# A change to a kernel

A Trainium2 kernel in Tile. Each change is traced through the code before it is run; then its result is given, and at the end why.

## The inputs

From the reference program:

~~~python
D_MODEL = 1024
BATCH = 1
SEQ = 2048
DEPTH = 1
D_MIX = D_MODEL
D_CONV = D_MIX // 2
CONV_GROUPS = 8
CONV_GROUP_DIM = D_CONV // CONV_GROUPS
CONV_K_MIX = 3
DN_HEADS = 4
DN_HEAD_DIM = (D_MIX - D_CONV) // DN_HEADS
DN_QK = DN_HEADS * DN_HEAD_DIM
DN_V = DN_HEADS * DN_HEAD_DIM
CONV_K_QKV = 4
CHUNK = 64
FFN_HIDDEN = ((8 * D_MODEL // 3 + 255) // 256) * 256
N_MOD = 6
EPS = 1e-6
P_IN = 3 * D_CONV + 2 * DN_QK + 2 * DN_V + 2 * DN_HEADS
kernel_name = 'hybrid_conv_deltanet_adaln_layer'
_drawn_inputs = setup_inputs
def setup_inputs(seed: int = 0) -> dict:
    key = jax.random.key(seed)
    ks = jax.random.split(key, 20)
    f32 = jnp.float32
    L, D = DEPTH, D_MODEL
    def normal(k, shape, scale):
        return jax.random.normal(k, shape, f32) * scale
    dt = jnp.exp(jax.random.uniform(ks[12], (L, DN_HEADS), f32) * (math.log(0.1) - math.log(0.001)) + math.log(0.001))
    return {
        'x': normal(ks[0], (BATCH, SEQ, D), 1.0),
        'c': normal(ks[1], (BATCH, D), 1.0),
        'w_ada': normal(ks[2], (L, D, N_MOD * D), 0.5 * D ** -0.5),
        'b_ada': normal(ks[3], (L, N_MOD * D), 0.02),
        'w_ada_final': normal(ks[4], (D, 2 * D), 0.5 * D ** -0.5),
        'b_ada_final': normal(ks[5], (2 * D,), 0.02),
        'g_norm_mix': 1.0 + normal(ks[6], (L, D), 0.1),
        'g_norm_ffn': 1.0 + normal(ks[7], (L, D), 0.1),
        'g_norm_final': 1.0 + normal(ks[8], (D,), 0.1),
        'w_in': normal(ks[9], (L, D, P_IN), D ** -0.5),
        'conv_w_mix': normal(ks[10], (L, CONV_K_MIX, D_CONV), CONV_K_MIX ** -0.5),
        'conv_w_qkv': normal(ks[11], (L, CONV_K_QKV, 2 * DN_QK + DN_V), CONV_K_QKV ** -0.5),
        'a_log': jnp.log(jax.random.uniform(ks[13], (L, DN_HEADS), f32, minval=1.0, maxval=16.0)),
        'dt_bias': dt + jnp.log(-jnp.expm1(-dt)),
        'g_conv_out': 1.0 + normal(ks[14], (L, D_CONV), 0.1),
        'g_dn_out': 1.0 + normal(ks[15], (L, DN_HEAD_DIM), 0.1),
        'w_out': normal(ks[16], (L, D_MIX, D), D_MIX ** -0.5),
        'w_gate_up': normal(ks[17], (L, D, 2 * FFN_HIDDEN), D ** -0.5),
        'w_down': normal(ks[18], (L, FFN_HIDDEN, D), FFN_HIDDEN ** -0.5),
    }
def setup_inputs(seed=0):
    import zlib
    import numpy as np
    out = dict(_drawn_inputs(seed))
    spreads = {}
    factors = {'a_log': 11.51,
     'g_conv_out': 3.069,
     'g_dn_out': 4.508,
     'g_norm_ffn': 2.769,
     'dt_bias': 2.739}
    for name, (base, spread) in spreads.items():
        noise = np.random.default_rng([zlib.crc32(name.encode()), seed]).standard_normal(out[name].shape)
        drawn = base * np.exp(spread * noise) if base else spread * noise
        out[name] = jnp.asarray(drawn.astype(out[name].dtype))
    for name, factor in factors.items():
        out[name] = (out[name] * factor).astype(out[name].dtype)
    return out
~~~

## The kernel

This version passes the check below. Parts that the changes do not touch are left out, as marked.

~~~python
from collections import defaultdict, deque
from contextlib import ExitStack
import numpy as np
import concourse.bass as bass
import concourse.bacc as bacc
import concourse.tile as tile
from concourse import mybir
from concourse.bass_utils import run_bass_kernel_spmd
from concourse._compat import with_exitstack
F32 = mybir.dt.float32
F32R = mybir.dt.float32r
AF = mybir.ActivationFunctionType
ALU = mybir.AluOpType
AX = mybir.AxisListType
PSUM = bass.MemoryType.PSUM
DRAM = bass.MemoryType.DRAM
P = 128
D = 1024
S = 2048
KD = D // P
DC = 512
NH = 4
FF = 2816
EPS = 1e-6
BLK = 512
NB = S // BLK
CH = BLK // P
BASE = 32
NBASE = P // BASE
LEVELS = (32,)
NF = FF // P
NCV, NLV, NCHN = 4, 6, 4
Q = 6
PRE = 3
KPS = 0, 2, 3, 1
POLL = -1
HALF = 1024
def constants():
    i = np.arange(P)
    r, c = i[:, None], i[None, :]
    parts = [r == c, r <= c, r > c, r // 64 == c // 64]
    for b in LEVELS:
        parts.append((r // (2 * b) == c // (2 * b)) & (r % (2 * b) < b) & (c % (2 * b) >= b))
    parts.append(r // BASE == np.arange(NBASE)[None, :])
    return np.ascontiguousarray(np.concatenate(parts, axis=1).astype(np.float32))
class Clock:
    AGAIN = {"EngineType.PE": 0.0, "EngineType.Pool": 0.14}
    COST = {"TensorTensor": (0.09, 1.05), "TensorScalarPtr": (0.14, 1.06), "TensorCopy": (0.08, 0.56),
            "Reciprocal": (0.08, 6.4), "TensorReduce": (0.08, 2.0), "StreamTranspose": (0.1, 1.05)}
    def __init__(self):
        self.pe, self.gaps, self.free_at = 0.0, defaultdict(lambda: [[0.0, 1e9]]), {}
        self.touched, self.used = defaultdict(list), defaultdict(float)
        self.slots, self.orders, self.begun = defaultdict(list), defaultdict(list), defaultdict(float)
        self.func, self.fast, self.pinned, self.kept = None, None, False, set()
# ... lines 55 to 70 left out
    def box(ap):
        dims, at = ap.ap, ap.offset
        if bass.MemoryType.DRAM in str(ap.space):
            return 0, 1, at, at + 1 + sum((n - 1) * abs(st) for st, n in dims)
        pitch, size = dims[0]
        p, f = divmod(at, pitch) if pitch else (0, at)
        return p, p + size if pitch else 128, f, f + 1 + sum((n - 1) * abs(st) for st, n in dims[1:])
    def ready(self, ap, write=False, eng=None):
        a, b, c, d = self.box(ap)
        return max([0.0] + [t + (0.2 if x != eng else self.AGAIN.get(eng, 0.1)) for (e, f, g, h), w, t, x in self.touched[ap.name]
                            if (w or write) and a < f and e < b and c < h and g < d])
    def touch(self, ap, write, end, eng):
        a, b, c, d = self.box(ap)
        rows = self.touched[ap.name]
        if write:
            rows[:] = [r for r in rows if not (a <= r[0][0] and r[0][1] <= b and c <= r[0][2] and r[0][3] <= d)]
        rows.append(((a, b, c, d), write, end, eng))
    def place(self, tensor):
        tag = getattr(tensor, "tag", None)
        if tag is None:
            return 0.0
        if tensor.name not in self.free_at:
            row, t = self.slots[tag], self.begun[tag]
            if len(row) >= tensor.tag_meta.bufs:
                old = row.pop(next((n for n, x in enumerate(row) if x not in self.kept), 0))
                t = max(t, self.used[old])
            row.append(tensor.name)
            self.free_at[tensor.name] = t
        return self.free_at[tensor.name]
    def next_free(self, name, n):
        tag = next((t for t in self.slots if t.startswith(name + "_")), None)
        row = [x for x in self.slots[tag] if x not in self.kept] if tag else []
        return max(self.used[x] for x in row[:n]) if len(row) >= 4 else 0.0
# ... lines 104 to 165 left out
    def skip(self, t):
        self.pe = max(self.pe, t)
    def order(self, eng, begin, i):
        if self.pinned:
            self.orders[eng].append((begin, len(self.orders[eng]), i))
    def pin(self, tc):
        edge = mybir.DependencyInfo(mybir.DependencyClass.NoSync, mybir.DependencyReason.DATA)
        for rows in self.orders.values():
            rows = [r[2] for r in sorted(rows, key=lambda r: r[:2])]
            for a, b in zip(rows, rows[1:]):
                tc.add_manual_dep(b, a.name, edge, reason="order")
@with_exitstack
def layer_kernel(ctx, tc, x, c, w_ada, b_ada, w_ada_final, b_ada_final, g_norm_mix, g_norm_ffn, g_norm_final,
# ... lines 179 to 182 left out
    w_ada, w_in, w_out, w_gate_up, w_down = w_ada[0], w_in[0], w_out[0], w_gate_up[0], w_down[0]
    mm = nc.tensor.matmul
    g0 = ctx.enter_context(tc.tile_pool(name="g0", bufs=1, side="left"))
    gr = ctx.enter_context(tc.tile_pool(name="gr", bufs=1, side="right"))
    wr = ctx.enter_context(tc.tile_pool(name="wr", bufs=4, side="left"))
    sp = ctx.enter_context(tc.tile_pool(name="sp", bufs=4, side="left"))
    wctx, rctx = ctx.enter_context(ExitStack()), ctx.enter_context(ExitStack())
    wc = wctx.enter_context(tc.tile_pool(name="wc", bufs=4, side="left"))
    dr = ctx.enter_context(tc.tile_pool(name="dr", bufs=1, space=DRAM))
    pd = ctx.enter_context(tc.tile_pool(name="pd", bufs=4, space=PSUM))
    pm = ctx.enter_context(tc.tile_pool(name="pm", bufs=4, space=PSUM))
    def dense_ps():
        return pd.tile([P, 512], F32, name="pd")
    def misc_ps():
        return pm.tile([P, 512], F32, name="pm")
    class Split:
        def __init__(self, ectx, lctx, right, small):
            self.right, self.small = right, small
            self.pr = ectx.enter_context(tc.tile_pool(name="pr", bufs=1, side="right"))
            self.pl = lctx.enter_context(tc.tile_pool(name="pl", bufs=1, side="left"))
            self.ps = lctx.enter_context(tc.tile_pool(name="ps", bufs=1, side="left"))
        def tile(self, shape, dtype, name, **kw):
            pool = self.pr if name in self.right else self.ps if name in self.small else self.pl
            return pool.tile(shape, dtype, name=name, **kw)
    def h4(t):
        return t.rearrange("p (a b) -> p a b", a=4)
    def bc(col, n):
        return col.unsqueeze(2).to_broadcast([P, col.shape[1], n])
    def bm(mat, a):
        return mat.unsqueeze(1).to_broadcast([P, a, mat.shape[1]])
# ... lines 213 to 216 left out
    FIRST_CHAINS = "head_chain", "diagonal_chain", "level_chain", "chunk_chain", "out_chain"
    def spawn(gen, delay=1):
        side.append([gen, delay, gen.__name__ not in FIRST_CHAINS])
        side.sort(key=lambda e: e[2])
    room = {}
    def take(tag, n):
        while room[tag] < n:
            yield POLL
        room[tag] -= n
    def take_now(tag, n):
        while room[tag] < n:
            tick(True)
        room[tag] -= n
    def give(tag, n):
        room[tag] += n
    def due(w, low):
        banks, w = (w[0], w[1:]) if isinstance(w[0], int) else (1, w)
        late, w = (w[0], w[1:]) if isinstance(w[0], float) else (0.3, w)
        return max([clock.next_free("pm", banks + low), *(clock.ready(t) for t in w)]) + late
    def tick(must=False):
# ... lines 237 to 255 left out
    def drain():
        while side:
            tick(True)
    def dmm(*args, **kw):
        mm(*args, **kw)
        count[0] += 1
        if count[0] % (Q // 2 if mixing[0] else Q) == 0:
            tick()
    crow = sp.tile([P, BLK], F32, name="ht", bufs=2)[:KD, :P]
    nc.scalar.dma_start(crow, c.rearrange("o (j p) -> (o j) p", p=P))
    ck = g0.tile([P, (4 + len(LEVELS)) * P + NBASE], F32, name="ck")
# ... lines 267 to 270 left out
    ones_r = g0.tile([P, P], F32R, name="ones_r")
    one = g0.tile([P, 1], F32, name="ss", bufs=4)
# ... lines 273 to 275 left out
    mhalf = g0.tile([P, CH], F32, name="mhalf")
    nc.vector.memset(mhalf, -0.5)
    epsc = g0.tile([P, 1], F32, name="epsc")
    nc.vector.memset(epsc, EPS)
    nc.gpsimd.memset(g0.tile([P, 32], F32, name="pad"), 0.0)
    nc.gpsimd.memset(gr.tile([P, 504], F32, name="pad"), 0.0)
    col = {}
    def columns(name, queue, rows):
        r0, n_all = 0, sum(cnt for _, _, cnt in rows)
        prow = sp.tile([P, BLK], F32, name="ht", bufs=2)[:n_all, :P]
        pc = g0.tile([P, n_all], F32, name=name)
        for n, ap, cnt in rows:
            queue.dma_start(prow[r0:r0 + cnt, :], ap)
            col[n] = pc[:, r0:r0 + cnt]
            r0 += cnt
        return prow, pc
    def turn(prow, pc):
        pt = misc_ps()
        n = pc.shape[1]
        nc.tensor.transpose(pt[:, :n], prow, ident[:n, :n])
        nc.scalar.copy(pc, pt[:, :n])
# ... lines 297 to 303 left out
    cs = g0.tile([P, KD], F32, name="cs")
# ... lines 305 to 307 left out
    lo_engines = deque()
    def raw_w(src, shape, name="wraw"):
        raw = wr.tile(shape, F32, name=name)
        nc.sync.dma_start(raw, src)
        return raw
    def split_w(raw, shape):
        hi = wc.tile(shape, F32R, name="whi")
        nc.scalar.copy(hi, raw)
        lo = wc.tile(shape, F32R, name="wlo")
        (lo_engines.popleft() if lo_engines else nc.vector).tensor_sub(lo, raw, hi.bitcast(F32))
        return hi, lo
    def col_strip(w, c0):
        shape = [P, KD, P]
        return split_w(raw_w(w[:, c0:c0 + P].rearrange("(k p) n -> p k n", p=P), shape), shape)
    def out_strip(n, kp):
        src = w_out[kp * 2 * P:(kp + 1) * 2 * P, n * 512:(n + 1) * 512].rearrange("(k p) n -> p k n", p=P)
        return split_w(raw_w(src, [P, 2, 512]), [P, 2, 512])
    rowv = {}
    def requests():
        for b in range(NB):
            for c0 in (2048, 1536, 2560, 3072):
                for h in range(NH):
                    yield col_strip, w_in, c0 + h * P
            for m in range(4):
                for c0 in (512, 1024, 0):
                    yield col_strip, w_in, c0 + m * P
            for n in range(2):
                for kp in KPS:
                    yield out_strip, n, kp
    reqs, ready, bg = requests(), deque(), deque()
    def fill(n):
        while len(ready) < n:
            r = next(reqs, None)
            if r is None:
                break
            ready.append(r[0](*r[1:]))
            if bg:
                try:
                    next(bg[0])
                except StopIteration:
                    bg.popleft()
    def next_w():
        fill(PRE + 1)
        return ready.popleft()
    def proj(ps, w, hh, hl, ks=range(KD)):
        wh, wl = w
        for k in ks:
            dmm(ps, wh[:, k, :], hh[:, k, :], start=(k == 0), stop=False)
            dmm(ps, wh[:, k, :], hl[:, k, :], start=False, stop=False)
            dmm(ps, wl[:, k, :], hh[:, k, :], start=False, stop=(k == KD - 1))
    temps = [wr, "wraw", 4]
    def temp(dtype=F32):
        return temps[0].tile([P, D], dtype, name=temps[1], bufs=temps[2])
    def mod_gen(w, c0, fin):
        acc = temp()
        clock.kept.add(acc.name)
        for k in range(KD):
            raw = temp()
            nc.sync.dma_start(raw, w[k * P:(k + 1) * P, c0:c0 + D])
            if k == 0:
                nc.vector.tensor_scalar_mul(acc, raw, cs[:, 0:1])
            else:
                nc.vector.scalar_tensor_tensor(acc, raw, cs[:, k:k + 1], acc, op0=ALU.mult, op1=ALU.add)
            yield
        yield from fin(acc)
        clock.kept.discard(acc.name)
    def settled(*tiles):
        yield
        yield
        while clock.pinned and due(tiles, 0) + 2 > clock.pe:
            yield
    def col_sums(acc, n):
        ps = dense_ps()
        for j in range(n):
            mm(ps[:, j * 16:(j + 1) * 16], acc[:, j * P:(j + 1) * P], ones[:, :16], start=True, stop=True)
        return ps[:, :n * 16].rearrange("p (j n) -> p j n", n=16)[:, :, 0]
    def to_col(acc, bias, t, gain=None):
        yield from settled(acc)
        nc.vector.tensor_add(t, col_sums(acc, KD), bias)
        if gain is not None:
            nc.vector.scalar_tensor_tensor(t, t, 1.0, gain, op0=ALU.add, op1=ALU.mult)
    def row_tile(t):
        return lambda ns, ps: nc.scalar.copy(t[:, ns], ps)
    def row_dram(t):
        def put(ns, ps):
            row = sp.tile([P, BLK], F32, name="ht", bufs=2)[0:1, :]
            nc.scalar.copy(row, ps[0:1, :])
            nc.sync.dma_start(t[:, ns], row)
        return put
    def to_row(acc, bias_row, put):
        brow = temp()[0:1, :]
        nc.sync.dma_start(brow, bias_row)
        nc.vector.tensor_add(acc[0:1, :], acc[0:1, :], brow)
        if mixing[0]:
            yield from settled(acc)
            for ns in (slice(n * 512, (n + 1) * 512) for n in range(2)):
                ps = misc_ps()
                mm(ps, ones, acc[:, ns], start=True, stop=True)
                put(ns, ps)
            return
# ... lines 408 to 411 left out
        for ns in halves:
            lo.append(sp.tile([P, BLK], F32R, name="ht", bufs=2))
# ... lines 414 to 420 left out
        clock.kept.discard(hi.name)
    def rms_scale(ss, n, n_el):
        nc.gpsimd.tensor_scalar(ss, ss, 1.0 / n_el, EPS, op0=ALU.mult, op1=ALU.add)
        nc.gpsimd.tensor_tensor(ss, ss, mhalf[:, :n], op=ALU.pow)
    def sum_squares(t):
        ss = g0.tile([P, 1], F32, name="ss", bufs=4)
        junk = sp.tile([P, D], mybir.dt.bfloat16, name="ht", bufs=2)
        nc.scalar.activation(junk, t, AF.Square, accum_out=ss)
        rms_scale(ss, 1, D)
        return ss
    def load_norm(src, pool, name):
        tiles = []
        for _ in load_norm_steps(src, pool, name, tiles):
            pass
        return tiles
    def load_norm_steps(src, pool, name, tiles):
        for i in range(CH):
            if i % 2 == 0:
                pair = pool.tile([P, 2, D], F32, name=name, bufs=2)
            xt = pair[:, i % 2, :]
            nc.sync.dma_start(xt, src[i])
            nc.scalar.activation(xt, xt, AF.Identity, scale=sum_squares(xt))
            tiles.append(xt)
            yield
    def transpose_k(tiles, k):
        ps = misc_ps()
        for i in range(CH):
            nc.tensor.transpose(ps[:, i * P:(i + 1) * P], tiles[i][:, k * P:(k + 1) * P], ident)
        return ps
    def scale_split(ps, k, gcol, scol, hh, hl):
        nc.scalar.activation(ps, ps, AF.Identity, scale=gcol[:, k:k + 1], bias=scol[:, k:k + 1])
        nc.scalar.copy(hh[:, k, :], ps)
        nc.vector.tensor_sub(hl[:, k, :], ps, hh[:, k, :].bitcast(F32))
    def transpose_split(tiles, gcol, scol, hh, hl):
        for k in range(KD):
            yield tuple(tiles)
            scale_split(transpose_k(tiles, k), k, gcol, scol, hh, hl)
    x1d = [dr.tile([P, D], F32, name=f"x1_{i}") for i in range(S // P)]
    gate_fd = dr.tile([1, D], F32, name="gate_fd")
    Gm, Sm, Gf, Sf = (g0.tile([P, KD], F32, name=n) for n in ("Gm", "Sm", "Gf", "Sf"))
    xTd = [dr.tile([KD, P, BLK], F32, name=f"xT{b}") for b in range(NB)]
    def second_norm(b):
        for i in range(CH):
# ... lines 464 to 467 left out
            for q in range(2):
# ... lines 469 to 472 left out
                t = sp.tile([P, BLK], F32, name="ht", bufs=2)
# ... lines 474 to 476 left out
    SUMS = ("A11", "A12", "S2", "S1", "S3", "S4", "A22")
    A = {}
    actx2 = ctx.enter_context(ExitStack())
    def split_k(hl, ks, t):
        hi, lo = (a[:, ks, :] for a in hl)
        nc.scalar.copy(hi, t)
        nc.vector.tensor_sub(lo, t, hi.bitcast(F32))
    def load_scaled(t, b, k):
        nc.sync.dma_start(t, xTd[b][k])
        nc.scalar.activation(t, t, AF.Identity, scale=Gf[:, k:k + 1], bias=Sf[:, k:k + 1])
    def first_sums(A):
        pool = actx2.enter_context(tc.tile_pool(name="pA", bufs=1, side="right", reuse_waits="tile"))
        def tiles(n):
            return [pool.tile([P, 4, BLK], F32R, name=n + e) for e in ("h", "l")]
        for n in SUMS[:-1]:
            A[n] = tiles(n)
        for k in range(4):
            t = pool.tile([P, 4, BLK], F32, name="A22" + "hl"[k % 2])
# ... lines 495 to 512 left out
    def last_sum(A):
        for q in range(2):
            t = temp().rearrange("p (k n) -> p k n", k=2)
            for k in range(2):
                load_scaled(t[:, k, :], 1, 4 + 2 * q + k)
            split_k(A["A22"], slice(2 * q, 2 * q + 2), t)
            yield 1
    sumd = {n: dr.tile([2, P, 2, BLK], F32, name=n + "d") for n in SUMS}
    def second_sums():
        def y():
            return temp()[:, :BLK]
        for k in range(4):
            def put(n, t):
                nc.sync.dma_start(sumd[n][k // 2, :, k % 2, :], t)
# ... lines 527 to 547 left out
    def refill(A, n):
        for q in range(2):
            t = temp().rearrange("p (k n) -> p k n", k=2)
            nc.sync.dma_start(t, sumd[n][q])
            split_k(A[n], slice(2 * q, 2 * q + 2), t)
    with ExitStack() as actx:
        ap_ = Split(rctx, actx, {"hTh", "hTl", "kq", "kd", "vt", "zs", "E", "X", "lv", "ch", "Dg", "state"},
                    {"halo0", "halo1", "uhalo0", "uhalo1", "edge", "uedge", "et", "strict_r", "gones_r", "junkd", "nk", "nq", "sk",
                     "bk", "rq", "cb", "ab2", "sp_y", "sp_n", "sp_e", "sp_s", "sp_z", "sp_p", "g", "beta",
                     "g_hi", "g_lo", "eg", "so"})
        hT = [ap_.tile([P, KD, BLK], F32R, name=n) for n in ("hTh", "hTl")]
        strict_r, gones_r = (ap_.tile([P, P], F32R, name=n) for n in ("strict_r", "gones_r"))
        def cv_tile(shape):
            return ap_.tile(shape, F32, name="cv", bufs=NCV)
        def lv_tile(shape, dtype=F32):
            return ap_.tile(shape, dtype, name="lv", bufs=NLV)
        def ch_tile(shape):
            return ap_.tile(shape, F32, name="ch", bufs=NCHN)
        def xblock(b):
            return load_norm([x[(b * CH + i) * P:(b * CH + i + 1) * P, :] for i in range(CH)], ap_, "kq")
        halo = ap_.tile([P, 12, 3], F32, name="halo0")
        uhalo = ap_.tile([P, 4, 2], F32, name="uhalo0")
        nc.gpsimd.memset(halo, 0.0)
        nc.gpsimd.memset(uhalo, 0.0)
        state = ap_.tile([P, NH * P], F32, name="state")
        xt0, pre = [], []
        xsteps = load_norm_steps([x[i * P:(i + 1) * P, :] for i in range(CH)], ap_, "kq", xt0)
        def part_mod(c0, js, slots):
            n = len(js) * P
            acc = ap_.tile([P, D], F32, name="zs" if c0 else "gate_m")[:, :n]
            for k in range(KD):
                raw = next(slots)[:, :n]
                nc.sync.dma_start(raw, w_ada[k * P:(k + 1) * P, c0 + js[0] * P:c0 + js[0] * P + n])
                if k == 0:
                    nc.vector.tensor_scalar_mul(acc, raw, cs[:, 0:1])
                else:
                    nc.vector.scalar_tensor_tensor(acc, raw, cs[:, k:k + 1], acc, op0=ALU.mult, op1=ALU.add)
                if k % 2:
                    next(xsteps, None)
            return acc
        def part_slots(names):
            while True:
                for n in names:
                    if n == "wraw":
                        yield wr.tile([P, D], F32, name=n)
                    elif n == "ym":
                        yield ap_.tile([P, BLK], F32, name=n, bufs=8)
                    else:
                        yield ap_.tile([P, D], F32, name=n)
        def part_norm(js, names):
            g, sh = Gm[:, js[0]:js[-1] + 1], Sm[:, js[0]:js[-1] + 1]
            b_g, gain, b_s = (col[n][:, js[0]:js[-1] + 1] for n in ("b_cm", "g_mix", "b_sm"))
            slots = part_slots(names)
            nc.scalar.copy(g, col_sums(part_mod(D, js, slots), len(js)))
            nc.gpsimd.tensor_add(g, g, b_g)
            nc.gpsimd.tensor_scalar_add(g, g, 1.0)
            nc.gpsimd.tensor_mul(g, g, gain)
            acc = part_mod(0, js, slots)
            if not pre:
                fill(4)
            early = [transpose_k(xt0, k) for k in js[:3]]
            nc.vector.tensor_add(sh, col_sums(acc, len(js)), b_s)
            for i, k in enumerate(js):
                scale_split(early[i] if i < len(early) else transpose_k(xt0, k), k, Gm, Sm, *hT)
        def part_proj(h):
            pre.append((ready.popleft(), dense_ps()))
            clock.kept.add(pre[-1][1].name)
            proj(pre[h][1], pre[h][0], *hT, ks=range(5))
        def proj_ab(ps, ks):
            for k in ks:
                mm(ps[:16, :], wabs[:, k, :], hT[0][:, k, :], start=(k == 0), stop=False)
                mm(ps[:16, :], wabs[:, k, :], hT[1][:, k, :], start=False, stop=(k == KD - 1))
        lo_engines.extend([nc.vector] + [nc.gpsimd] * 3)
        big = ["kd", "vt", "yah", "yal"]
        part_norm(range(5), ["wraw"] * 4 + big)
        wab = g0.tile([P, KD, 8], F32, name="wab")
        nc.sync.dma_start(wab, w_in[:, 3584:3592].rearrange("(k p) n -> p k n", p=P))
        wabs = g0.tile([P, KD, 16], F32R, name="wabs")
        nc.scalar.copy(wabs[:, :, 0:8], wab)
        nc.gpsimd.tensor_sub(wabs[:, :, 8:16], wab, wabs[:, :, 0:8].bitcast(F32))
        ps_ab = misc_ps()
        clock.kept.add(ps_ab.name)
        proj_ab(ps_ab, range(5))
        for h in range(2):
            part_proj(h)
        part_norm(range(5, KD), ["ym"] * 8 + big)
        for h in range(2, NH):
            part_proj(h)
        nc.sync.dma_start(ck[:, P:], cst[:, P:])
        cols_b = columns("pcb", nc.sync, [("cw_mix", conv_w_mix.rearrange("o t (j p) -> (o t j) p", p=P), 12),
                                          ("cw_qkv", conv_w_qkv.rearrange("o t (j p) -> (o t j) p", p=P), 48),
                                          ("g_conv", g_conv_out.rearrange("o (j p) -> (o j) p", p=P), 4),
                                          ("g_dn", g_dn_out, 1)])
        turn(*cols_b)
        def cast_row(name, ap):
            t = g0.tile([P, NH], F32, name=name)
            nc.sync.dma_start(t, ap.to_broadcast([P, NH]))
            return t
        alog, dtb = cast_row("alog", a_log), cast_row("dtb", dt_bias)
        nexpa = g0.tile([P, NH], F32, name="nexpa")
        nc.scalar.copy(strict_r, strict)
        nc.scalar.copy(gones_r, gones)
        gate_m = ap_.tile([P, D], F32, name="gate_m")
        bg.append(mod_gen(w_ada, 2 * D, lambda acc: to_row(acc, b_ada[:, 2 * D:3 * D], row_tile(gate_m))))
        for b in range(NB):
            hh, hl = hT
            room.update(lv=NLV, cv=NCV, ch=NCHN)
            if b:
                spawn(second_norm(b - 1), 4)
            if b == 1:
                bg.append(mod_gen(w_ada, 4 * D, lambda acc: to_col(acc, col["b_cf"], Gf, col["g_ffn"])))
                bg.append(mod_gen(w_ada, 3 * D, lambda acc: to_col(acc, col["b_sf"], Sf)))
            if b == 2:
                bg.append(mod_gen(w_ada, 5 * D, lambda acc: to_row(acc, b_ada[:, 5 * D:6 * D], row_dram(gate_fd))))
            nhalo = ap_.tile([P, 12, 3], F32, name=f"halo{(b + 1) % 2}")
            nuh = ap_.tile([P, 4, 2], F32, name=f"uhalo{(b + 1) % 2}")
            edge = ap_.tile([P, 12, 3], F32, name="edge")
            uedge = ap_.tile([P, 4, 2], F32, name="uedge")
            kT = ap_.tile([P, NH, BLK], F32, name="kq", bufs=2)
            qT = ap_.tile([P, NH, BLK], F32, name="kq", bufs=2)
            kd = ap_.tile([P, NH, CH, P], F32, name="kd")
            vt = ap_.tile([P, CH, NH, P], F32, name="vt")
            mxq = ap_.tile([P, 3, BASE, BASE // 2], F32, name="yal")
            xq, mq = mxq[:, 0], mxq[:, 1:3].rearrange("p a s c -> p (a s c)").rearrange("p (s c) -> p s c", c=BASE)
            zs = ap_.tile([P, NH, BLK], F32, name="zs")
            junkd = ap_.tile([P, P], mybir.dt.bfloat16, name="junkd")
            nk, nq, sk, bk, rq = (ap_.tile([P, NH, CH], F32, name=n) for n in ("nk", "nq", "sk", "bk", "rq"))
            yah = ap_.tile([P, NH, BLK], F32R, name="yah")
            yal = ap_.tile([P, NH, BLK], F32R, name="yal")
            Ed, Ms, Mms, Xs, ybs = [], [], [], [], []
            done = {"k": 0, "q": 0, "v": 0, "kk": 0, "inv": 0, "vt": 0, "rq": 0, "z": 0, "ya": 0, "mx": 0, "dg": 0}
            def t16(name):
                return ap_.tile([P, CH, NH], F32, name=name)
            def brd(v):
                return v.unsqueeze(1).to_broadcast([P, CH, NH])
            def to_tokens(src):
                ps = misc_ps()
                for j in range(CH):
                    nc.tensor.transpose(ps[:, j * P:(j + 1) * P], src[:, j * P:(j + 1) * P], ident)
                return ps
            def sumsq(ps, acc, h):
                for j in range(CH):
                    js = slice(j * P, (j + 1) * P)
                    nc.scalar.activation(junkd, ps[:, js], AF.Square, accum_out=acc[:, h, j:j + 1])
            def wait(key, n):
                while done[key] < n:
                    yield POLL
            def head_chain(ps, b=b):
# ... lines 696 to 703 left out
                ab2 = ap_.tile([P, CH, 16], F32, name="ab2")
# ... lines 705 to 710 left out
                ex = ap_.tile([P, 2, CH, NH], F32, name="sp_e")
# ... lines 712 to 731 left out
                g_hi = ap_.tile([P, CH, NH], F32R, name="g_hi")
# ... lines 733 to 744 left out
                eg = ap_.tile([P, 3, CH, NH], F32, name="eg")
                nc.scalar.activation(eg.rearrange("p a j h -> p (a j h)"), ps[:, :48], AF.Exp)
                done["eg"] = eg
                for h in range(NH):
# ... lines 749 to 759 left out
                    e = ap_.tile([P, CH, P], F32, name="E", bufs=4)
# ... lines 761 to 763 left out
                Dg = ap_.tile([P, NH, CH, BASE], F32, name="Dg")
                for h in range(NH):
# ... lines 766 to 778 left out
                    M = ap_.tile([P, CH, P], F32, name="ym", bufs=8)
# ... lines 780 to 788 left out
                dm = dr.tile([nblk, P, BASE], F32, name=f"dm{b}")
                dx = dr.tile([2, nblk, P, HB], F32, name=f"dx{b}")
# ... lines 791 to 810 left out
                xc = ap_.tile([P, 2, NH * CH, HB], F32, name="Dg")
# ... lines 812 to 817 left out
                for h in range(NH):
                    X = ap_.tile([P, CH, P], F32, name="X", bufs=4)
# ... lines 820 to 826 left out
            def level_chain(hs):
                H = P // 2
                def hh4(t):
                    return t.rearrange("p (j c) -> p j c", j=CH)
# ... lines 831 to 852 left out
                T, Y = {}, {}
# ... lines 854 to 878 left out
            def q_chain():
                for h in range(NH):
                    yield from wait("q", h + 1)
                    yield from wait("kk", h + 1)
                    yield 2, qT[:, h, :]
                    sumsq(to_tokens(qT[:, h, :]), nq, h)
                    pkq = misc_ps()
                    for j in range(CH):
                        js = slice(j * P, (j + 1) * P)
                        mm(pkq[:, js], kT[:, h, js], qT[:, h, js], start=True, stop=True)
                    nc.vector.tensor_mul(Ed[h], h4(pkq), Ed[h])
                    nc.gpsimd.tensor_scalar_add(nq[:, h], nq[:, h], EPS)
                    nc.gpsimd.tensor_tensor(rq[:, h], nq[:, h], mhalf[:, :CH], op=ALU.pow)
                    nc.gpsimd.tensor_scalar_mul(rq[:, h], rq[:, h], float(P) ** -0.5)
                    yield 1
                done["rq"] = 1
            def diagonal_chain(M, dst):
                yield from take("lv", 1)
                md = lv_tile([P, CH, NBASE, BASE])
                nc.gpsimd.tensor_mul(md, M.rearrange("p j (b c) -> p j b c", c=BASE), by_base(BASE))
                yield md,
                nc.vector.tensor_reduce(dst, md.rearrange("p j b c -> p j c b"), op=ALU.add, axis=AX.X)
                give("lv", 1)
                mm_ = ap_.tile([P, CH, P], F32, name="ym", bufs=8)
                nc.gpsimd.tensor_mul(mm_, M, bm(lmask[LEVELS[0]], CH))
                Mms.append(mm_)
                done["dg"] += 1
            def by_base(n):
                return bmask.unsqueeze(1).unsqueeze(3).to_broadcast([P, CH, NBASE, n])
            def v_chain(h, src):
                while "sk" not in done:
                    yield POLL
                yield src, sk
                pv = to_tokens(src)
                give("cv", 1)
                nc.vector.tensor_mul(vt[:, :, h, :], h4(pv), bc(sk[:, h], P))
                done["vt"] += 1
            def chunk_chain():
                yield from wait("vt", NH)
                yield from wait("inv", 2)
                yield from wait("rq", 1)
                eg = done["eg"]
                hsl = [slice(h * P, (h + 1) * P) for h in range(NH)]
                for j in range(CH):
# ... lines 923 to 928 left out
                    if first:
                        R = vt[:, j]
                    else:
# ... lines 932 to 938 left out
                        R = ch_tile([P, NH, P])
# ... lines 940 to 949 left out
                    W = ch_tile([P, NH, P])
# ... lines 951 to 965 left out
            def out_chain(j, o):
                hsl = [slice(h * P, (h + 1) * P) for h in range(NH)]
                so = ap_.tile([P, NH], F32, name="so", bufs=2)
# ... lines 969 to 981 left out
                nc.vector.scalar_tensor_tensor(oT, oT, col["g_dn"], zs[:, :, j * P:(j + 1) * P],
                                               op0=ALU.mult, op1=ALU.mult)
                ybh = ap_.tile([P, NH, P], F32R, name="ym", bufs=8)
                ybl = ap_.tile([P, NH, P], F32R, name="ym", bufs=8)
                nc.scalar.copy(ybh, oT)
                nc.vector.tensor_sub(ybl, oT, ybh.bitcast(F32))
                give("ch", 1)
                clock.kept.discard(o.name)
                ybs.append((ybh, ybl))
            def conv(cv, u, taps, back):
                n = len(taps) - 1
                nc.vector.tensor_scalar_mul(cv, u, taps[n])
                for t in range(n - 1, -1, -1):
                    nc.vector.scalar_tensor_tensor(cv[:, n - t:], u[:, :BLK - n + t], taps[t], cv[:, n - t:],
                                                   op0=ALU.mult, op1=ALU.add)
                nc.vector.tensor_add(cv[:, :n], cv[:, :n], back)
            def halo_terms(sums, raw, taps):
                k, n = raw.shape[1:]
                taps = taps.rearrange("p (t m) -> p t m", m=k)
                part = ap_.tile([P, k, n], F32, name="et")
                for i in range(n):
                    tap = taps[:, i, :].unsqueeze(2).to_broadcast([P, k, n - i])
                    nc.gpsimd.tensor_mul(part[:, :, i:] if i else sums, raw[:, :, i:], tap)
                    if i:
                        nc.gpsimd.tensor_add(sums[:, :, :n - i], sums[:, :, :n - i], part[:, :, i:])
            if b:
                ps_ab = misc_ps()
            proj_ab(ps_ab, range(0 if b else 5, KD))
            clock.kept.discard(ps_ab.name)
            spawn(head_chain(ps_ab), 1)
            spawn(q_chain(), 1)
            for key, c0, dstT in (("k", 2048, kT), ("q", 1536, qT), ("v", 2560, None)):
                clock.pinned = clock.pinned or key == "q"
                for h in range(NH):
                    m = (c0 - 1536) // P + h
                    if pre:
                        w, ps = pre.pop(0)
                        proj(ps, w, hh, hl, range(5, KD))
                        clock.kept.discard(ps.name)
                        fill(h + 1)
                    else:
                        w, ps = next_w(), dense_ps()
                        proj(ps, w, hh, hl)
                    take_now("cv", 1)
                    cv = cv_tile([P, BLK])
                    conv(cv, ps, [col["cw_qkv"][:, t * 12 + m:t * 12 + m + 1] for t in range(4)], halo[:, m, :])
                    nc.scalar.copy(edge[:, m, :], ps[:, BLK - 3:])
                    nc.scalar.activation(cv if dstT is None else dstT[:, h, :], cv, AF.Silu)
                    done[key] += 1
                    if dstT is not None:
                        give("cv", 1)
                    else:
# ... lines 1034 to 1036 left out
            for h in range(NH):
                w = next_w()
                ps = dense_ps()
                proj(ps, w, hh, hl)
                nc.scalar.activation(zs[:, h, :], ps, AF.Silu)
                done["z"] += 1
            def mix_chain(m, cv):
# ... lines 1044 to 1087 left out
            for n in range(2):
# ... lines 1089 to 1115 left out
                for t in range(CH):
                    row = b * CH + t
                    take_now("cv", 1)
                    xr = ap_.tile([P, BLK], F32, name="cb", bufs=2)
# ... lines 1120 to 1127 left out
    final_d = {n: dr.tile([1, D], F32, name=n) for n in ("go_d", "so_d")}
# ... lines 1129 to 1131 left out
    fp = fctx.enter_context(tc.tile_pool(name="fp", bufs=1, side="left", reuse_waits="tile"))
    temps[:] = fp, "y", 3
    NPAIR = NF // 2
    ORDER = ("A11", "S1", "A12", "S2", "S4", "S3", "A22")
    FIRST = ("A11", "A21", "A12", "A22")
    actd = {(hf, i): dr.tile([CH, P, len(ORDER), P], F32, name=f"act{hf}_{i}") for hf in range(2) for i in range(NPAIR)}
    def load_strips(m):
        return [raw_w(w_gate_up[:, c0:c0 + P].rearrange("(k p) n -> p k n", p=P), [P, KD, P])
                for c0 in (m * P, FF + m * P)]
    def bg_step():
        if bg:
            try:
                next(bg[0])
            except StopIteration:
                bg.popleft()
    def prep_weights(raw, W):
# ... lines 1148 to 1153 left out
        t3 = fp.tile(half, F32, name="T3", bufs=2)
# ... lines 1155 to 1162 left out
        hi = fp.tile(half, F32R, name="t3h", bufs=2)
        lo = fp.tile(half, F32R, name="t3l", bufs=2)
# ... lines 1165 to 1170 left out
    def product(ps, w, a, start):
        (wh, wl, k0), (ah, al) = w, a
        for k in range(4):
            first = dict(start=start and k == 0, skip_group_check=not start)
            dmm(ps, wh[:, k0 + k, :], ah[:, k, :], stop=False, **first)
            first["start"] = False
            dmm(ps, wh[:, k0 + k, :], al[:, k, :], stop=False, **first)
            dmm(ps, wl[:, k0 + k, :], ah[:, k, :], stop=k == 3, **first)
    def sg_tile():
        return fp.tile([P, BLK], F32, name="sg", bufs=6)
    def store(hf, i, j, t):
        nc.sync.dma_start(actd[hf, i][:, :, j, :].rearrange("c p t -> p c t"), h4(t))
    def pair_sums(hf, i, acts):
# ... lines 1184 to 1190 left out
        for o, f, a, c_ in (("S1", "add", "A21", "A22"), ("S3", "subtract", "A11", "A21"),
                            ("S2", "subtract", "S1", "A11"), ("S4", "subtract", "A12", "S2")):
            t[o] = fp.tile([P, BLK], F32, name="S", bufs=4)
# ... lines 1194 to 1196 left out
    def second_half():
        yield from second_norm(NB - 1)
        yield from second_sums()
    jobs, sums = deque(), deque()
    def work():
        for q in (jobs, sums):
            while q:
                try:
                    next(q[0])
                    break
                except StopIteration:
                    q.popleft()
    def work_off():
        while jobs or sums:
            work()
    strips = [(hf, m) for hf in range(2) for m in range(NF)]
    raws, Ws, acts = {}, {}, {}
    def load_next():
        s = next(strip_it, None)
        if s is not None:
            raws[s] = load_strips(s[1])
    def prep_next():
        s = next(prep_it, None)
        if s is not None:
            Ws[s] = {}
            jobs.append(prep_weights(raws.pop(s), Ws[s]))
    def run(hf, ms, refills):
        W = [Ws.pop((hf, m)) for m in ms]
# ... lines 1225 to 1264 left out
        for i, w in enumerate(W):
            product(c_[i], w["B22"], A["S4"], False)
            nc.vector.tensor_add(s2[i], s2[i], c_[i])
            t = fp.tile([P, BLK], F32, name="act", bufs=4)
# ... lines 1269 to 1273 left out
        def tail(i):
            t = fp.tile([P, BLK], F32, name="act", bufs=4)
            nc.scalar.activation(t, a[i], AF.Silu)
            nc.vector.tensor_mul(t, t, s5[i])
            acts["A2" + "12"[ms[i] % 2]] = t
            work()
# ... lines 1280 to 1287 left out
    h0, h1 = slice(0, 512), slice(512, D)
    def cut(hl, s):
        return [t[:, s] for t in hl]
    def prep_first():
        first_w["gate"] = wr.tile([P, D], F32, name="wraw")
        nc.sync.dma_start(first_w["gate"], gate_fd.to_broadcast([P, D]))
        raw = [raw_w(w_down[m * P:(m + 1) * P, :], [P, D]) for m in range(2)]
        def steps():
            yield
            yield
            for r in raw:
                nc.gpsimd.tensor_mul(r, r, first_w["gate"])
            yield
            for k, r in zip("12", raw):
                x = split_w(r, [P, D])
                DW[0]["B" + k + "1"], DW[0]["B" + k + "2"] = cut(x, h0), cut(x, h1)
                yield
# ... lines 1305 to 1334 left out
    dp = ctx.enter_context(tc.tile_pool(name="dp", bufs=1, side="right", reuse_waits="tile"))
# ... lines 1336 to 1341 left out
    def load_item(n):
# ... lines 1343 to 1346 left out
        for i in groups[g]:
            w = 4 if i == 0 else 7
            raw = dp.tile([P, 7, P], F32, name="ra", bufs=3)[:, :w, :]
            nc.sync.dma_start(raw, actd[s // CH, i][s % CH][:, :w, :])
            raws[n].append(raw)
        if g == 0:
            for u in range(2):
                t = dp.tile([P, D], F32, name=f"acc{s}_{u}")
                nc.sync.dma_start(t, x1d[s // CH * 8 + u * CH + s % CH])
                accs[s, u] = t
    def lo_engine(g, q, e):
        return nc.vector if (e == "x" if g == last else q == 0 and g) else nc.gpsimd
    def split_item(n):
# ... lines 1360 to 1363 left out
        for q, (i, raw) in enumerate(zip(groups[g], raws.pop(n))):
            X = {}
            for e, c0, c1 in (("x", 0, 5 if i else 4),) + ((("y", 5, 7),) if i else ()):
                hl = [dp.tile([P, 5 if e == "x" else 2, P], F32R, name=e + p, bufs=4 if e == "x" else 6) for p in "hl"]
# ... lines 1368 to 1387 left out
    dwa = ctx.enter_context(tc.tile_pool(name="dwa", bufs=1, side="left", reuse_waits="tile"))
    def d_tile(k, n, e):
        if k == 2:
            return wc.tile([P, n], F32R, name="whi" if e == "h" else "wlo")
        if n > 512:
            return dwa.tile([P, n], F32R, name="d" + e, bufs=6)
        return sp.tile([P, n], F32R, name="ht", bufs=2) if k else dwa.tile([P, n], F32R, name="v" + e)
    def d_pair(k, n):
        return [d_tile(k, n, e) for e in "hl"]
    def hi_part(hl, raw):
        nc.scalar.copy(hl[0], raw)
    def lo_part(hl, raw):
        nc.vector.tensor_sub(hl[1], raw, hl[0].bitcast(F32))
    def load_pair(i):
        raws["w", i] = [raw_w(w_down[m * P:(m + 1) * P, :], [P, D]) for m in (2 * i, 2 * i + 1)]
    def gate_pair(i):
        for r in raws["w", i]:
            for hs in (h0, h1):
                nc.gpsimd.tensor_mul(r[:, hs], r[:, hs], gate_f[:, hs])
                yield
    def down_weights(i, between):
        k, W = (i - 1) % 3, DW[i]
        raw = raws.pop(("w", i))
        (b11, b12), (b21, b22) = ((r[:, h0], r[:, h1]) for r in raw)
        t = dp.tile([P, D], F32, name="T")
# ... lines 1413 to 1441 left out
    def prep_group(g):
# ... lines 1443 to 1450 left out
        if g == last:
            yield
            for n in ("go_d", "so_d", "g"):
                fin[n] = wr.tile([P, D], F32, name="wraw")
# ... lines 1455 to 1461 left out
    def dproduct(ps, parts, start):
        for q, (a, w) in enumerate(parts):
            (ah, al), (wh, wl) = a, w
            first = dict(start=start and q == 0, skip_group_check=not start)
            dmm(ps, ah, wh, stop=False, **first)
            first["start"] = False
            dmm(ps, ah, wl, stop=False, **first)
            dmm(ps, al, wh, stop=q == len(parts) - 1, **first)
    def add(s, u, ns, ps):
        nc.vector.tensor_add(accs[s, u][:, ns], accs[s, u][:, ns], ps)
    def row(s, u):
        r = s // CH * 8 + u * CH + s % CH
        return slice(r * P, (r + 1) * P)
    def finish(s, u):
        t = accs[s, u]
        ss = sum_squares(t)
        yield 3
        for hs in (h0, h1):
            p = misc_ps()
            nc.scalar.activation(p, t[:, hs], AF.Identity, scale=ss)
            nc.vector.tensor_mul(t[:, hs], p, fin["go_d"][:, hs])
            nc.gpsimd.tensor_add(t[:, hs], t[:, hs], fin["so_d"][:, hs])
            yield 1
        yield 1
        nc.sync.dma_start(out[row(s, u), :], t)
    def finish_last(s, u):
        a, go, so = accs[s, u], fin["go_d"], fin["so_d"]
        m = dp.tile([P, D], F32, name="T")[:, h0]
        s2 = [g0.tile([P, 1], F32, name="ss", bufs=4) for _ in range(2)]
        junk = sp.tile([P, D], mybir.dt.bfloat16, name="ht", bufs=2)
# ... lines 1492 to 1499 left out
        c0, c1 = slice(0, 256), slice(256, 512)
# ... lines 1501 to 1508 left out
    for n, (g, s) in enumerate(items):
# ... lines 1510 to 1512 left out
        G, X = groups[g], acts_d.pop(n)
        ahead = split_item(n + 1)
        def parts(a, w):
            return [(x[a], DW[i][w]) for x, i in zip(X, G)]
# ... lines 1517 to 1556 left out
        def p7(a=a, s=s, q=parts("S3", "T3")):
            dproduct(a, q, False)
            add(s, 1, h1, a)
        def p4(a=a, s=s, q=parts("A22", "T4"), g=g):
            dproduct(a, q, False)
            add(s, 1, h0, a)
            if g == last and s < 2 * CH - 1:
                spawn(finish(s, 1), 1)
# ... lines 1565 to 1569 left out
    for _ in end:
        pass
    drain()
_INS = ["x", "c", "w_ada", "b_ada", "w_ada_final", "b_ada_final", "g_norm_mix", "g_norm_ffn", "g_norm_final",
        "w_in", "conv_w_mix", "conv_w_qkv", "a_log", "dt_bias", "g_conv_out", "g_dn_out", "w_out", "w_gate_up",
        "w_down"]
def kernel(**inputs):
# ... lines 1577 to 1580 left out
    for n, a in given.items():
        arrays[f"in_{n}_dram"] = a
        args.append(nc.dram_tensor(f"in_{n}_dram", a.shape, mybir.dt.from_np(a.dtype), kind="ExternalInput").ap())
    args.append(nc.dram_tensor("out_0_dram", (1, S, D), F32, kind="ExternalOutput").ap())
# ... lines 1585 to 1589 left out
~~~

## The check

Each version is built for the chip and then run in the instruction-level simulator with its race detector on. The run must end, and the outputs must be finite and agree with the reference within bounds. A version can fail by a data race, a semaphore race, a deadlock, NaN or inf, wrong values, a read of memory that it has not written, or a refusal by the build. The simulator fills memory that was never written with NaN and refuses most reads of bytes that still belong to an earlier tile. Tile gives a tile its slot at its first write; tiles of one tag take their slots in the order in which the code first writes them, while other ready work may be reordered; a deadlock over slots is found when the kernel is built. The race detector takes semaphore waits and drains, with what follows from them, as order. Queue order serves between TensorE's matmuls and transposes, except in the row-tile case below; on another engine it does not order a compute instruction's write after an earlier compute instruction's read, whatever the distance. It also counts as data races, when nothing orders them, two engines on one PSUM bank and 32-partition quadrant, reads included; two matmuls from different row tiles of one tiling mode into one bank and quadrant; and two Pool instructions in which different Q7 cores both read or both write the same 16 partitions, the cores being counted from each operand's start partition. A wait on an engine's compute instruction covers its earlier compute instructions. Most reads of SBUF or PSUM bytes last written under another tensor's name are refused, padding included.

## Change 1, to the kernel above

~~~diff
--- before.py
+++ after.py
@@ -570,69 +570,95 @@
         nc.gpsimd.memset(halo, 0.0)
         nc.gpsimd.memset(uhalo, 0.0)
         state = ap_.tile([P, NH * P], F32, name="state")
-        xt0, pre = [], []
-        xsteps = load_norm_steps([x[i * P:(i + 1) * P, :] for i in range(CH)], ap_, "kq", xt0)
-        def part_mod(c0, js, slots):
-            n = len(js) * P
-            acc = ap_.tile([P, D], F32, name="zs" if c0 else "gate_m")[:, :n]
+        PARTS = range(3), range(3, 6), range(6, KD)
+        pre = []
+        pairs = [ap_.tile([P, 2, D], F32, name="kq", bufs=2) for _ in range(2)]
+        xt0 = [pairs[i // 2][:, i % 2, :] for i in range(CH)]
+        def x_load(i):
+            nc.sync.dma_start(xt0[i], x[i * P:(i + 1) * P, :])
+        def x_norm():
+            ss = []
+            for i in range(CH + 1):
+                if i < CH:
+                    ss.append(sum_squares(xt0[i]))
+                if i:
+                    nc.scalar.activation(xt0[i - 1], xt0[i - 1], AF.Identity, scale=ss[i - 1])
+        def part_slots():
+            while True:
+                for _ in range(8):
+                    yield ap_.tile([P, BLK], F32, name="ym", bufs=8)
+                for n in ("kd", "vt", "yah", "yal"):
+                    t = ap_.tile([P, 4, BLK], F32, name=n)
+                    for i in range(4):
+                        yield t[:, i]
+        def part_raw(c0, js):
             for k in range(KD):
-                raw = next(slots)[:, :n]
-                nc.sync.dma_start(raw, w_ada[k * P:(k + 1) * P, c0 + js[0] * P:c0 + js[0] * P + n])
+                raw = next(slots)[:, :len(js) * P]
+                nc.sync.dma_start(raw, w_ada[k * P:(k + 1) * P, c0 + js[0] * P:c0 + (js[-1] + 1) * P])
+                yield k, raw
+        def part_sums(c0, js):
+            n = len(js)
+            if c0 and js[0] == 0:
+                ps = dense_ps()
+                for k, raw in part_raw(c0, js):
+                    for j in range(n):
+                        mm(ps[:, j:j + 1], raw[:, j * P:(j + 1) * P], cs[:, k:k + 1], start=k + j == 0,
+                           stop=k == KD - 1, skip_group_check=True)
+                return ps[:, :n]
+            acc = ap_.tile([P, D], F32, name="zs" if c0 else "gate_m")[:, :n * P]
+            for k, raw in part_raw(c0, js):
                 if k == 0:
                     nc.vector.tensor_scalar_mul(acc, raw, cs[:, 0:1])
                 else:
                     nc.vector.scalar_tensor_tensor(acc, raw, cs[:, k:k + 1], acc, op0=ALU.mult, op1=ALU.add)
-                if k % 2:
-                    next(xsteps, None)
-            return acc
-        def part_slots(names):
-            while True:
-                for n in names:
-                    if n == "wraw":
-                        yield wr.tile([P, D], F32, name=n)
-                    elif n == "ym":
-                        yield ap_.tile([P, BLK], F32, name=n, bufs=8)
-                    else:
-                        yield ap_.tile([P, D], F32, name=n)
-        def part_norm(js, names):
+            return col_sums(acc, n)
+        def part_norm(js):
             g, sh = Gm[:, js[0]:js[-1] + 1], Sm[:, js[0]:js[-1] + 1]
             b_g, gain, b_s = (col[n][:, js[0]:js[-1] + 1] for n in ("b_cm", "g_mix", "b_sm"))
-            slots = part_slots(names)
-            nc.scalar.copy(g, col_sums(part_mod(D, js, slots), len(js)))
-            nc.gpsimd.tensor_add(g, g, b_g)
-            nc.gpsimd.tensor_scalar_add(g, g, 1.0)
-            nc.gpsimd.tensor_mul(g, g, gain)
-            acc = part_mod(0, js, slots)
-            if not pre:
-                fill(4)
-            early = [transpose_k(xt0, k) for k in js[:3]]
-            nc.vector.tensor_add(sh, col_sums(acc, len(js)), b_s)
-            for i, k in enumerate(js):
-                scale_split(early[i] if i < len(early) else transpose_k(xt0, k), k, Gm, Sm, *hT)
-        def part_proj(h):
+            if js[0] == 0:
+                x_load(0)
+                x_load(1)
+            nc.vector.tensor_add(g, part_sums(D, js), b_g)
+            nc.vector.scalar_tensor_tensor(g, g, 1.0, gain, op0=ALU.add, op1=ALU.mult)
+            if js[0] == 0:
+                x_load(2)
+                x_load(3)
+                x_norm()
+            sums = part_sums(0, js)
+            if len(pre) < NH:
+                fill(2)
+            early = [transpose_k(xt0, k) for k in js]
+            nc.vector.tensor_add(sh, sums, b_s)
+            for ps, k in zip(early, js):
+                scale_split(ps, k, Gm, Sm, *hT)
+        def part_start():
             pre.append((ready.popleft(), dense_ps()))
             clock.kept.add(pre[-1][1].name)
-            proj(pre[h][1], pre[h][0], *hT, ks=range(5))
         def proj_ab(ps, ks):
             for k in ks:
                 mm(ps[:16, :], wabs[:, k, :], hT[0][:, k, :], start=(k == 0), stop=False)
                 mm(ps[:16, :], wabs[:, k, :], hT[1][:, k, :], start=False, stop=(k == KD - 1))
-        lo_engines.extend([nc.vector] + [nc.gpsimd] * 3)
-        big = ["kd", "vt", "yah", "yal"]
-        part_norm(range(5), ["wraw"] * 4 + big)
+        slots = part_slots()
+        lo_engines.extend([nc.vector] * 4)
+        part_norm(PARTS[0])
+        for h in range(2):
+            part_start()
+            proj(pre[h][1], pre[h][0], *hT, ks=PARTS[0])
+        part_norm(PARTS[1])
         wab = g0.tile([P, KD, 8], F32, name="wab")
         nc.sync.dma_start(wab, w_in[:, 3584:3592].rearrange("(k p) n -> p k n", p=P))
         wabs = g0.tile([P, KD, 16], F32R, name="wabs")
         nc.scalar.copy(wabs[:, :, 0:8], wab)
         nc.gpsimd.tensor_sub(wabs[:, :, 8:16], wab, wabs[:, :, 0:8].bitcast(F32))
+        for h in range(2):
+            proj(pre[h][1], pre[h][0], *hT, ks=PARTS[1])
+        for h in range(2, NH):
+            part_start()
+            proj(pre[h][1], pre[h][0], *hT, ks=range(6))
         ps_ab = misc_ps()
         clock.kept.add(ps_ab.name)
-        proj_ab(ps_ab, range(5))
-        for h in range(2):
-            part_proj(h)
-        part_norm(range(5, KD), ["ym"] * 8 + big)
-        for h in range(2, NH):
-            part_proj(h)
+        proj_ab(ps_ab, range(6))
+        part_norm(PARTS[2])
         nc.sync.dma_start(ck[:, P:], cst[:, P:])
         cols_b = columns("pcb", nc.sync, [("cw_mix", conv_w_mix.rearrange("o t (j p) -> (o t j) p", p=P), 12),
                                           ("cw_qkv", conv_w_qkv.rearrange("o t (j p) -> (o t j) p", p=P), 48),
@@ -1006,7 +1032,7 @@
                         nc.gpsimd.tensor_add(sums[:, :, :n - i], sums[:, :, :n - i], part[:, :, i:])
             if b:
                 ps_ab = misc_ps()
-            proj_ab(ps_ab, range(0 if b else 5, KD))
+            proj_ab(ps_ab, range(0 if b else 6, KD))
             clock.kept.discard(ps_ab.name)
             spawn(head_chain(ps_ab), 1)
             spawn(q_chain(), 1)
@@ -1016,7 +1042,7 @@
                     m = (c0 - 1536) // P + h
                     if pre:
                         w, ps = pre.pop(0)
-                        proj(ps, w, hh, hl, range(5, KD))
+                        proj(ps, w, hh, hl, PARTS[2])
                         clock.kept.discard(ps.name)
                         fill(h + 1)
                     else:
~~~

### Trace

1. The hunks in order.
 - Hunk 1a: `xsteps` goes. `pairs` makes two "kq" tiles, `xt0` becomes four views, and `x_load`/`x_norm` replace the interleaved loads. Touches "kq", "ss", "ht".
 - 1b: `part_slots` yields 8 "ym" tiles, then quarters of [P,4,BLK] tiles "kd", "vt", "yah", "yal".
 - 1c: `part_sums` sums the scale of the first part on TensorE in one "pd" bank; the others use `acc` ("zs" or "gate_m") and `col_sums`, also "pd".
 - 1d: `part_norm` runs over three parts, 3+3+2 values of k. Bias and gain arithmetic moves from Pool to Vector.
 - 1e: `part_start` and explicit `proj` calls replace `part_proj`; all four heads start before `part_norm(PARTS[2])`. `ps_ab` covers k 0..5.
 - 1f: four Vector entries in `lo_engines`.
 - Hunks 2 and 3: the remainder of `proj_ab` and `proj` becomes k 6..7.

2. x path. `pairs[i // 2][:, i % 2, :]` is [P, D], and the tag "kq" has bufs=2, so both fit. Loads 0 and 1 are issued first, 2 and 3 later, all before `x_norm`. At i=0 the squares of tile 0 are summed; at i=1 tile 1 is summed and tile 0 scaled; at i=4 only tile 3 is scaled. Each half is loaded before it is read. At most two statistics are pending against four "ss" slots. `kT` and `qT` take the slots later, after the transposes. No fault here.

3. Raw slots. Part 0 takes 8 "ym" for the scale, then four quarters of "kd" and four of "vt" for the shift. Part 1 takes "yah" and "yal", then 8 "ym". Part 2 takes "kd", "vt", then "yah", "yal". Each raw piece is 384 or 256 columns inside a 512-column quarter, and the DMA covers exactly what is read. The large tags have one slot, and their previous raw tile has readers that finish without the next one. A tile is 4*512*4 = 8192 bytes, equal to the later `kd` [P,4,4,128], so these tags do not grow.

4. Accumulation in one bank. For k=0, j=0 `start` is True; for k=0, j=1 and 2 it is False, and so for all k=1..7. Does j=1 add onto old data? By the Trainium skill's PSUM page, the first matmul's flag clears the written-bits of the whole bank on the quadrants written, here all four because M=128. Column 1 at k=0 therefore overwrites, and at k=1 adds; column 2 behaves alike. No second start strikes the bank. Operands: `raw` [128,128] stationary and `cs` [128,1] moving, both fp32 in SBUF. The sum over partitions and k is the intended vector. That suspicion is closed by the single start.

5. Gain arithmetic. `tensor_add(g, part_sums(D, js), b_g)` has one PSUM input and one SBUF input on Vector, which is legal. Then (g+1)*gain equals the earlier two Pool operations. The `Gm`, `Sm` slices are 0:3, 3:6, 6:8, which together cover 8 columns.

6. "pm" banks, four of them. Part 0 takes three `early` tiles; part 1 takes three. `ps_ab` is then opened and stays live. Part 2 takes two. Peak 3 out of 4, so this pool has room.

7. Weight strips, "whi"/"wlo" with 4 slots each. Part 0 has `len(pre)`=0, `fill(2)` gives two, and both are popped. Part 1 has 2 < 4, and `fill(2)` gives two more. Part 2 has `len(pre)`=4 and fills none. Four strips live, four slots. In the main loop `fill(1)` comes after head 0's last matmuls, so a slot can open. The strips hold. The four `lo_engines` entries serve just these four.

8. "pd" banks: `dense_ps` uses `pd` with bufs=4. Do the heads' open accumulators leave a bank for part 2? Order of first writes:
 - T1: part 0 scale sums, released after its `tensor_add`.
 - T2: part 0 `col_sums` for shift, released after `sh`.
 - T3, T4: `pre[0]`, `pre[1]`, written by `proj(..., ks=PARTS[0])`; still open.
 - T5, T6: part 1's two `col_sums`, in the two other slots, each released after its add.
 - T7, T8: `pre[2]`, `pre[3]`, written by `proj(..., ks=range(6))`; they take the two slots that T5 and T6 leave.
 Now T3, T4, T7, T8 are live, four out of four.
 - T9: `part_norm(PARTS[2])` calls `part_sums(D, range(6, 8))`. `c0 and js[0] == 0` is False, so it reaches `col_sums(acc, n)`, whose first line is `ps = dense_ps()`. The first write is its matmul, and it needs a fifth slot.

9. Can one of the four be released before T9 is written? The readers of `pre[0]` are `conv(cv, ps, ...)` and the `edge` copy in the block loop, which follow `proj(ps, w, hh, hl, PARTS[2])`. That proj reads `hh[:, 6, :]` and `hh[:, 7, :]`. Those are written by `scale_split(ps, k, Gm, Sm, *hT)` for k 6 and 7, with `scale=gcol[:, 6:7]`, that is `Gm[:, 6:8]`, written by the `tensor_add` that reads T9. So T9 waits for the release of a head's bank, that release waits for the head's last matmuls, they wait for `hT` k 6..7, and those wait for T9. The cycle is closed for all four heads.

10. Could reordering break it? Tiles of one tag are first written in code order, so T9 cannot precede T7 and T8. `clock.kept` only alters the estimated clock and frees no slot. `pm` and `pd` together are 8 banks, the whole of PSUM, so there is no spare one. The removed code started heads 0 and 1 before its last `part_norm` and heads 2 and 3 after it, so two "pd" slots were free for `col_sums`; that margin is exactly what the move consumes.

11. Split of k in the rest. `proj` for heads 0 and 1 covers 0..2, 3..5, 6..7; heads 2 and 3 cover 0..5, 6..7; `proj_ab` 0..5, 6..7. Start at k=0, stop at k=7. These sums would be complete if the schedule existed. `tick` is partly left out, but no side chain has been spawned in the printed prologue, and no chain could release a head's bank.

12. Weighing. The column-wise accumulation, raw slots and gain arithmetic hold. The one fault is a cyclic wait for a "pd" slot, certain on every schedule and met while the kernel is built, before any value is computed. The forecast is a deadlock over slots at the first `col_sums` of `PARTS[2]`.

Verdict before the run: it deadlocks (chance of passing: 3 in 100).

### Result

The version deadlocked.

~~~text
DeadlockException: Deadlock detected!
Tile whi_632 (needed by I-633, InstTensorCopy from kernel.py::315) is waiting for a slot of tag 'whi' (without tag= or offset=, a tile's tag is its name) of pool 'wc' (bufs=4); all of that tag's slots are held by whi_255, whi_261, whi_366, whi_372.
Tile pd_494 (needed by I-495, InstMatmult from kernel.py::382) is waiting for a slot of tag 'pd' (without tag= or offset=, a tile's tag is its name) of pool 'pd' (bufs=4); all of that tag's slots are held by pd_290, pd_300, pd_424, pd_443.
Tile wraw_683 (needed by I-684, InstDMACopy from kernel.py::366) is waiting for a slot of tag 'wraw' (without tag= or offset=, a tile's tag is its name) of pool 'wr' (bufs=4); all of that tag's slots are held by wraw_630, wraw_636, wraw_654, wraw_677.
If the tiles on a line above must be live at the same time, raise bufs= for their tag or give some of them another tag.
  line 1611, in kernel: with tile.TileContext(nc) as tc:
~~~

## Trying a fix

Steps 8 to 10 found it: pd_494 is T9, held off by the four head accumulators pd_290, pd_300, pd_424 and pd_443. A repair must supply the last part's sums a bank elsewhere; "pm" has one, so all four heads can still start early.

~~~diff
--- before.py
+++ after.py
@@ -377,6 +377,6 @@
         while clock.pinned and due(tiles, 0) + 2 > clock.pe:
             yield
-    def col_sums(acc, n):
-        ps = dense_ps()
+    def col_sums(acc, n, bank=dense_ps):
+        ps = bank()
         for j in range(n):
             mm(ps[:, j * 16:(j + 1) * 16], acc[:, j * P:(j + 1) * P], ones[:, :16], start=True, stop=True)
@@ -612,5 +612,5 @@
                 else:
                     nc.vector.scalar_tensor_tensor(acc, raw, cs[:, k:k + 1], acc, op0=ALU.mult, op1=ALU.add)
-            return col_sums(acc, n)
+            return col_sums(acc, n, misc_ps if len(pre) == NH else dense_ps)
         def part_norm(js):
             g, sh = Gm[:, js[0]:js[-1] + 1], Sm[:, js[0]:js[-1] + 1]
~~~

With four heads in `pre`, both sums of `PARTS[2]` use "pm". The peak there is `ps_ab`, the shift sums and two `early` tiles: exactly four. The scale sums are released by the add that reads them, so nothing there waits for a head. The waits for "whi" and "wraw" lie in the block loop and should clear once the heads finish. The remaining risk is a fault in the rewritten prologue that the deadlock hid. Chance of passing: 83 in 100.

The patched version passed the check.

The pass confirms that giving both sums of `PARTS[2]` to "pm" removes the cycle, and that the "whi" and "wraw" waits cleared with it; the patched version was not run on a chip. The patch cures the fault and takes back no part of the change: all four heads still start before the last norm. It gives up slack in "pm", by count full while the last shift sums are live. The default argument keeps `dense_ps` for other callers. A bank elsewhere was not the only possible repair: starting fewer heads before the last norm would also leave "pd" slots for its sums, but it would take back part of the change.

## Why change 1 failed

The rule, from Tile's slot allocation and the message, is that when all of a tag's slots are held, a tile's first write waits until a slot of its tag is released. A tag whose every holder needs the waiting tile's result can never supply one. Before the change only heads 0 and 1 were open during the last `part_norm`, which left two "pd" slots for its sums.

On a chip. The build stops while the instructions are being ordered, so no program exists and nothing reaches a chip.

The trace in hindsight. Steps 8 to 10 decided the case, and they hold. The message confirms the count of open heads, and the patched version, which moves only the last part's sums, passes with all four heads still open there.

Step 7's four live strips agree with the "whi" line. Step 11 noted that `tick` is partly left out, but the finding did not rest on it. The failing build stopped before any value was computed; the patched version ran to the end with the single-start accumulation of step 4 unchanged, and its outputs agreed with the reference within bounds.

To carry over. When a change opens more long-lived PSUM accumulators before a helper that takes a tile of the same tag, count the live tiles at the helper's first write. If they fill the tag, check whether any of them can be released without the new tile's result.
